# A change to a kernel

A Trainium2 kernel in Tile. Each change is traced through the code before it is run; then its result is given, and at the end why.

## The inputs

From the reference program:

~~~python
D_MODEL = 1024
BATCH = 1
SEQ = 1024
DEPTH = 2
DEC_BATCH = 8
DEC_SEQ = 8
PAST_LEN = 1024
PAGE_SIZE = 128
N_MIXERS = 2
N_NSA_LAYERS = (DEPTH + 1) // 2
N_DIFF_LAYERS = DEPTH // 2
NSA_HEADS = 16
NSA_KV_HEADS = 2
NSA_HEAD_DIM = D_MODEL // NSA_HEADS
NSA_GROUP = NSA_HEADS // NSA_KV_HEADS
CMP_BLOCK = 32
CMP_STRIDE = 16
CMP_HIDDEN = 4 * NSA_HEAD_DIM
SEL_BLOCK = 64
SEL_TOPK = 16
WINDOW = 512
NSA_IN = NSA_HEADS * NSA_HEAD_DIM + 6 * NSA_KV_HEADS * NSA_HEAD_DIM + 3 * NSA_HEADS
DIFF_HEADS = 8
DIFF_DIM = D_MODEL // (2 * DIFF_HEADS)
DIFF_IN = 3 * D_MODEL
D_FF = 4 * D_MODEL
Q_BLOCK = 128
ROPE_THETA = 10000.0
EPS = 1e-6
NEG = -1e30
FORCE = 1e6
kernel_name = "nsa_diffattn_hybrid_step"
_drawn_inputs = setup_inputs
def setup_inputs(seed: int = 0) -> dict:
    key = jax.random.key(seed)
    ks = jax.random.split(key, 24)
    nrm = jax.random.normal
    f32 = jnp.float32
    n_pages = PAST_LEN // PAGE_SIZE
    n_used = DEC_BATCH * n_pages
    n_pool = n_used + n_used // 4
    perm = jax.random.permutation(ks[0], n_pool)
    page_table = perm[:n_used].reshape(DEC_BATCH, n_pages).astype(jnp.int32)
    Hk, dh = NSA_KV_HEADS, NSA_HEAD_DIM
    return {
        "x_prompt": nrm(ks[1], (BATCH, SEQ, D_MODEL), f32),
        "x_sample": nrm(ks[2], (DEC_BATCH, DEC_SEQ, D_MODEL), f32),
        "cache_nsa_cmp": nrm(ks[3], (N_NSA_LAYERS, n_pool, PAGE_SIZE, 2, Hk, dh), f32),
        "cache_nsa_sel": nrm(ks[4], (N_NSA_LAYERS, n_pool, PAGE_SIZE, 2, Hk, dh), f32),
        "state_nsa_win": nrm(ks[5], (N_NSA_LAYERS, DEC_BATCH, min(WINDOW, PAST_LEN), 2, Hk, dh), f32),
        "cache_diff_kv": nrm(ks[6], (N_DIFF_LAYERS, n_pool, PAGE_SIZE, 2, DIFF_HEADS, 2 * DIFF_DIM), f32),
        "page_table": page_table,
        "norm_mix": 1.0 + 0.02 * nrm(ks[7], (DEPTH, D_MODEL), f32),
        "norm_mlp": 1.0 + 0.02 * nrm(ks[8], (DEPTH, D_MODEL), f32),
        "norm_final": 1.0 + 0.02 * nrm(ks[9], (D_MODEL,), f32),
        "nsa_w_in": nrm(ks[10], (N_NSA_LAYERS, D_MODEL, NSA_IN), f32) * D_MODEL ** -0.5,
        "nsa_cmp_pe": 0.1 * nrm(ks[11], (N_NSA_LAYERS, 2, CMP_BLOCK, dh), f32),
        "nsa_cmp_w1": nrm(ks[12], (N_NSA_LAYERS, 2, CMP_BLOCK * dh, CMP_HIDDEN), f32) * (CMP_BLOCK * dh) ** -0.5,
        "nsa_cmp_w2": nrm(ks[13], (N_NSA_LAYERS, 2, CMP_HIDDEN, dh), f32) * CMP_HIDDEN ** -0.5,
        "nsa_w_out": nrm(ks[14], (N_NSA_LAYERS, NSA_HEADS * dh, D_MODEL), f32) * (NSA_HEADS * dh) ** -0.5,
        "diff_w_in": nrm(ks[15], (N_DIFF_LAYERS, D_MODEL, DIFF_IN), f32) * D_MODEL ** -0.5,
        "diff_lambda": 0.1 * nrm(ks[16], (N_DIFF_LAYERS, 4, DIFF_DIM), f32),
        "diff_subnorm": 1.0 + 0.02 * nrm(ks[17], (N_DIFF_LAYERS, 2 * DIFF_DIM), f32),
        "diff_w_out": nrm(ks[18], (N_DIFF_LAYERS, D_MODEL, D_MODEL), f32) * D_MODEL ** -0.5,
        "mlp_w_up": nrm(ks[19], (DEPTH, D_MODEL, D_FF), f32) * D_MODEL ** -0.5,
        "mlp_w_down": nrm(ks[20], (DEPTH, D_FF, D_MODEL), f32) * D_FF ** -0.5,
    }
def setup_inputs(seed=0):
    import zlib
    import numpy as np
    out = dict(_drawn_inputs(seed))
    spreads = {}
    factors = {'norm_mix': 2.776, 'norm_final': 2.848, 'diff_subnorm': 7.243}
    for name, (base, spread) in spreads.items():
        noise = np.random.default_rng([zlib.crc32(name.encode()), seed]).standard_normal(out[name].shape)
        drawn = base * np.exp(spread * noise) if base else spread * noise
        out[name] = __import__('jax').numpy.asarray(drawn.astype(out[name].dtype))
    for name, factor in factors.items():
        out[name] = (out[name] * factor).astype(out[name].dtype)
    return out
~~~

## The kernel

This version passes the check below. Parts that the changes do not touch are left out, as marked.

~~~python
import math
from contextlib import ExitStack
import numpy as np
import concourse.bass as bass
import concourse.tile as tile
from concourse import mybir
F32 = mybir.dt.float32
F32R = mybir.dt.float32r
BF = mybir.dt.bfloat16
I32 = mybir.dt.int32
AF = mybir.ActivationFunctionType
OP = mybir.AluOpType
# ... lines 13 to 15 left out
T = 1088
NP = 1024
# ... lines 18 to 21 left out
TRB, SB, AVB, KTB, KTT, VTB, VLAG, WTB, PLAG, PB, SEND = 3, 3, 2, 6, 4, 4, 5, 4, 6, 4, 0.92
# ... lines 23 to 27 left out
class Pool:
    def __init__(self, pool):
        self.pool = pool
    def __call__(self, name, shape, dt=F32, bufs=None):
        if bufs is None:
# ... lines 33 to 42 left out
def run(gen):
    for _ in gen:
        pass
def stagger(gens):
    order = [(t + (i + 0.5) * d / n, k) for k, (t, d, n, _) in enumerate(gens) for i in range(n)]
    for _, k in sorted(order):
        next(gens[k][3], None)
    for g in gens:
        run(g[3])
class Step:
# ... lines 53 to 62 left out
    def pool(self, ctx, bufs=1, space=None, side=None):
        self.n_pool += 1
        kw = {"reuse_waits": "tile"} if space is None else {"space": space, "reuse_waits": "tile"}
        if side is not None:
            kw["side"] = side
        return Pool(ctx.enter_context(self.tc.tile_pool(name=f"p{self.n_pool}", bufs=bufs, **kw)))
# ... lines 69 to 81 left out
    def tr(self, out, x, n):
        return self.nc.tensor.transpose(out, x, self.ident[:n, :n])
    def rsqrt(self, pool, y, m):
# ... lines 85 to 88 left out
        for _ in range(3):
# ... lines 90 to 92 left out
    def pages(self, b):
# ... lines 94 to 97 left out
        if len(self.page_dmas) >= 12:
            with self.tc.issue_after(self.page_dmas[-12].ins):
# ... lines 100 to 107 left out
    def setup(self, ctx):
# ... lines 109 to 112 left out
        self.zq = self.dram("zq", [T, 1024])
        self.zkv = self.dram("zkv", [T, 768])
        self.zg = self.dram("zg", [64, 48])
        self.zq2 = [self.dram(f"zq2{i}", [T, 512]) for i in range(2)]
# ... lines 117 to 129 left out
        self.x_saved = self.dram("x_saved", [128, 8, T])
    def new_x(self, ctx):
        self.xT = self.pool(ctx, side="right")("xT", [128, 8, T])
    def new_w(self, ctx):
        self.wp = self.pool(ctx, bufs=2, side="right")
# ... lines 135 to 137 left out
    def new_h(self, ctx):
        hp = self.pool(ctx, side="right")
        self.hh = hp("hh", [128, 8, T], F32R)
        self.hl = hp("hl", [128, 8, T], F32R)
        self.acc = hp("acc", [128, T])
# ... lines 143 to 145 left out
    def new_o(self, ctx):
        self.op = self.pool(ctx, bufs=9)
        return [self.op("oT", [128, T]) for _ in range(8)]
# ... lines 149 to 162 left out
        ps = pp("tr", [128, 4, 128])[:, 0, 0:32]
        self.tr(ps, rows, 32)
        nc.vector.tensor_copy(self.gam.rearrange("p (l i) k -> p i l k", i=2), ps.rearrange("p (i l k) -> p i l k", i=2, l=2))
    def load_x(self, sp, pp, t, ssq):
# ... lines 167 to 175 left out
        for half in range(2):
            ks = slice(half * 4, half * 4 + 4)
            ps = pp("tr", [128, 4, 128])[:, :, :n]
            for i in range(4):
                kt = 4 * half + i
                self.tr(ps[:, i, :], xt[:n, kt * 128:(kt + 1) * 128], n)
# ... lines 182 to 193 left out
        nc.vector.tensor_reduce(ssq[:n, t:t + 1], part[:n], AX.X, OP.add)
    def feed(self, sq, gi, kt, c0, c1):
        nc = self.nc
        x = self.xT[:, kt, c0:c1]
        if gi is not None:
            g = self.gam[:, gi, kt:kt + 1]
            h = self.hh[:, kt, c0:c1]
            nc.scalar.activation(h, x, AF.Copy, scale=g)
            nc.vector.scalar_tensor_tensor(self.hl[:, kt, c0:c1], x, g, h.bitcast(F32), op0=OP.mult, op1=OP.subtract)
        a = self.acc[:, c0:c1]
        if kt == 0:
# ... lines 205 to 209 left out
        eng = nc.vector if kt == 7 else eng
# ... lines 211 to 225 left out
        ps = self.pp(tag, [128, 512], bufs=4)
# ... lines 227 to 243 left out
    def in_proj(self, w, chunks, evac, load=False):
        nc = self.nc
        with ExitStack() as ctx:
            lp, fp, sp, wp = (self.pool(ctx) for _ in range(4))
# ... lines 248 to 252 left out
            for c0, c1 in chunks:
                nw = c1 - c0
                whs, wls = [], []
                for kt in range(0, 8, 2):
                    raw = self.raw().rearrange("p (k c) -> p k c", k=2)
                    nc.sync.dma_start(raw[:, :, :nw], w[kt * 128:(kt + 2) * 128, c0:c1].rearrange("(k p) c -> p k c", p=128))
                    for i in range(2):
                        first = not load and c0 == chunks[0][0] and kt == 0
# ... lines 261 to 271 left out
                for t in range(NT) if c0 != chunks[-1][0] else (8, *range(8)):
# ... lines 273 to 279 left out
                    for kt in range(8):
                        o = ps[:n, :nw]
                        self.mm(o, self.hh[:, kt, ts], whs[kt][:, :nw], kt == 0, False)
                        self.mm(o, self.hh[:, kt, ts], wls[kt][:, :nw], False, False)
                        self.mm(o, self.hl[:, kt, ts], whs[kt][:, :nw], False, kt == 7)
                    evac(sp, t, n, c0, ps[:n, :nw])
                load = False
    def nsa_in(self):
# ... lines 288 to 293 left out
        def evac(sp, t, n, c0, ps):
            rs = slice(t * 128, t * 128 + n)
            rt = (self.r8 if c0 < 1024 else self.rn)[:n, t:t + 1]
            st = sp("st", [128, 512], bufs=3)
            w = ps.shape[-1]
            wz = min(w, 512) if c0 != 1536 else 256
            nc.scalar.activation(st[:n, :wz], ps[:, :wz], AF.Copy, scale=rt)
            tab = self.rope_t[:, t, :]
            if c0 < 1024:
                ro = sp("ro", [128, 512], bufs=3)
                self.rope(sp, ro[:n], st[:n], tab, n, 8, "")
                nc.sync.dma_start(self.zq[rs, c0:c0 + 512], ro[:n])
                with self.tc.issue_after(self.x_in.ins):
# ... lines 307 to 312 left out
            if c0 == 1024:
                self.rope(sp, st[:n, 256:384], st[:n, 256:384], tab, n, 2, "k")
                nc.sync.dma_start(flat(o_cmp[i])[lr, :], st[:n, 0:256])
                nc.sync.dma_start(flat(o_sel[i])[lr, :], st[:n, 256:512])
                nc.sync.dma_start(self.zkv[rs, 0:512], st[:n])
                return
            self.rope(sp, st[:n, 0:128], st[:n, 0:128], tab, n, 2, "k")
            self.x_in = nc.sync.dma_start(self.zkv[rs, 512:768], st[:n, 0:256])
            if 4 <= t < 8:
                nc.sync.dma_start(flat(o_win[0])[(t - 4) * 128:(t - 3) * 128, :], st[:n, 0:256])
            elif t == 8:
                ow = o_win[1][0].rearrange("b t e h d -> b t (e h d)")
                for b in range(8):
                    nc.sync.dma_start(ow[b, 504:512, :], st[b * 8:b * 8 + 8, 0:256])
# ... lines 327 to 333 left out
    def rows(self, b, e, split=False):
        nc, io = self.nc, self.io
        cache = io["cache_nsa_cmp"][0].rearrange("n (r q) e h d -> n r q e h d", q=2)
        zc = self.zkv[0:NP, 0:256].rearrange("(r q) (e x) -> r q e x", q=2, e=2)
# ... lines 338 to 357 left out
    def compress(self, keep, keep_s, side, n_side):
# ... lines 359 to 364 left out
        with ExitStack() as ctx:
            xe = [self.pool(ctx), None]
            wa = self.pool(ctx)
            wps = [self.pool(ctx, bufs=2) for _ in range(2)]
            kp, sp, xo, cp, xe[1] = (self.pool(ctx) for _ in range(5))
# ... lines 370 to 373 left out
            W, st = {}, {}
            def weights(e):
                W[e] = [[], []]
                for j in range(0, 16, 4):
                    raw = self.early.pop(("w", e, j), None)
                    if raw is None:
# ... lines 380 to 397 left out
            def gather(e, half, hs=(0, 1)):
                ns = 4 + half
                n = ns * 64
                X = st.setdefault((e, half), {})
                for h in hs:
                    xp, bufs = (xo, 2) if half else (xe[h], 1)
                    X[h] = [xp(f"x{x}", [128, 8, 322], F32R, bufs=bufs) for x in "hl"]
                    for x in X[h]:
                        self.gathered = nc.gpsimd.memset(x[:, :, n:min(n + 4, 322)].bitcast(F32), 0.0)
                if half == 0:
                    if 0 in hs:
                        pe = self.pe = sp("pe", [128, 16], bufs=2)
                        nc.sync.dma_start(pe, io["nsa_cmp_pe"][0, e].rearrange("(j q) d -> (q d) j", q=2))
                    pv = self.pe.rearrange("p (a j) -> p j a", a=2)
                    for h in hs:
                        xh, xl = X[h]
                        self.hi("a", xh[:, :, n:n + 2], pv)
                        self.lo("v", xl[:, :, n:n + 2], pv, xh[:, :, n:n + 2])
                for s in range(ns):
                    b = 4 * half + s
                    tl = self.early.get((b, e))
                    if tl is None:
                        nat = self.rows(b, e)
                        tl = cp("cp", [128, 4, 2, 2, 64], bufs=2)
                        for q in range(2):
                            self.hi("pv"[q], tl[:, :, :, q, :], nat[:, :, q, :].rearrange("p i (h d) -> p i h d", h=2))
                    cs = slice(s * 64, s * 64 + 64)
                    for h in hs:
                        ps = trp("trc", [128, 4, 128])
                        for i in range(4):
                            self.tr(ps[:, i, :], tl[:, i, h].rearrange("p q d -> p (q d)"), 128)
                        pv = ps.rearrange("p i (n j) -> p j (i n)", j=8)
                        self.hi("a", X[h][0][:, :, cs], pv)
                        self.lo("v", X[h][1][:, :, cs], pv, X[h][0][:, :, cs])
                    yield
            def hidden(e, half):
                w1h, w1l, w2h, w2l, bias = W[e]
                w = 258 if half == 0 else 320
                for h in range(2):
                    xh, xl = st[e, half][h]
# ... lines 438 to 472 left out
                    self.hi("a", kcn[e][:, 2 * half:2 * half + 2, hs], ps[:, 0:2, :])
                    if half:
                        self.hi("a", kcn[0][:64, 4, hs] if e == 0 else self.vcp[:64, hs], ps[:64, 2, :])
                    yield
            def keys():
                kr = self.natp("nat", [128, 4, 2, 128]).rearrange("p a b c -> p (a b) c")
                for i in range(5):
                    n = 128 if i < 4 else 64
                    self.rope(sp, kr[:n, i, :], kcn[0][:n, i, :], ropec, n, 2, "c")
                yield
                ps = trp("trc", [128, 4, 128])
                for i in range(4):
                    self.tr(ps[:, i, :], kr[:, i, :], 128)
                self.hi("a", kcT, ps.rearrange("p a b -> p (a b)"))
                ps = trp("trc", [128, 64])
                self.tr(ps, kr[:64, 4, :], 64)
                self.hi("a", self.kcpT, ps)
# ... lines 490 to 496 stand in the diff
            stagger(gens)
    def qk_prep(self, ps, base, hi, lo, hi2=None):
        src = ps[base:base + 64]
        self.hi("a", hi, src)
        if hi2 is not None:
            self.hi("p", hi2, hi.bitcast(F32))
        self.lo("v", lo, src, hi)
    def prompt_keys(self, kp, sp, tr):
        nc, io = self.nc, self.io
        cmN = self.cmN = kp("cmN", [128, 8, 64], BF)
        tmp = sp("qn", [128, 8, 128], bufs=1).rearrange("p a b -> p (a b)")
        nc.sync.dma_start(tmp[:, 0:512], io["c_cn"])
        nc.vector.tensor_copy(cmN.rearrange("p a b -> p (a b)"), tmp[:, 0:512])
        vis = kp("vis", [128, 1])
        nc.vector.tensor_reduce(vis, cmN[:, 0, :], AX.X, OP.max)
        nc.vector.tensor_scalar(vis, vis, 0.0, None, op0=OP.is_equal)
# ... lines 513 to 515 left out
        A, B, V = self.A, self.B, self.V = {}, {}, {0: self.vcp}
        for br in (1, 2):
            src = self.zkv[0:NP, br * 256:br * 256 + 256].rearrange("(t p) c -> p t c", p=128)
            kn = sp("qn", [128, 8, 128], bufs=1)
            nc.sync.dma_start(kn, src[:, :, 0:128])
            V[br] = kp(f"V{br}", [128, 8, 128])
            nc.sync.dma_start(V[br], src[:, :, 128:256])
            for k in range(2):
                A[br, k] = kp(f"A{br}{k}", [128, off[br] + NP], F32R)
                B[br, k] = kp(f"B{br}{k}", [128, off[br] + NP], F32R)
                nc.gpsimd.memset(B[br, k][64 - k * 64:128 - k * 64].bitcast(F32), 0.0)
            pieces = [(None, 0)] if br == 1 else []
            for q, o in pieces + [(0, off[br]), (1, off[br] + 512)]:
                if q is None:
                    ps, n = self.kcpT, 64
                else:
                    ps, n = tr([128, 512]), 512
                    for i in range(4):
                        self.tr(ps[:, i * 128:i * 128 + 128], kn[:, 4 * q + i, :], 128)
                for k in range(2):
                    ks = slice(k * 64, k * 64 + 64)
                    a = A[br, k][:, o:o + n]
                    self.qk_prep(ps, k * 64, a[ks], B[br, k][ks, o:o + n], a[64 - k * 64:128 - k * 64])
                yield
    def nsa_prompt(self, oT):
        nc, io = self.nc, self.io
        cmN, A, B, V = self.cmN, self.A, self.B, self.V
        with ExitStack() as ctx:
# ... lines 544 to 546 left out
            st = {}
            def prep(p):
                k = p // 4
                X = [(sp if p % 2 else qp)("X", [128, NP], F32R, bufs=2) for _ in range(2)]
                st[p] = X
                qn = qp("qn", [128, 8, 128])
                last = nc.sync.dma_start(qn, self.zq[0:NP, p * 128:p * 128 + 128].rearrange("(t p) c -> p t c", p=128))
                with self.tc.issue_after(last.ins):
                    nc.sync.dma_start(io["o7"][0, p, 0:504], io["state_nsa_win"][0, p, 8:512])
                for g in range(2):
                    cs = slice(g * 512, g * 512 + 512)
                    ps = trp("tr", [128, 512]) if p else Sp("S", [128, 1024])[:, 0:512]
                    for i in range(4):
                        self.tr(ps[:, i * 128:i * 128 + 128], qn[:, 4 * g + i, :], 128)
                    for s in range(2):
                        self.qk_prep(ps, s * 64, X[s][k * 64:k * 64 + 64, cs], X[s][64 - k * 64:128 - k * 64, cs])
                        yield
            def score(p, i, s):
                k = p // 4
                X = st[p][s]
# ... lines 567 to 569 left out
                P = sp("P", [128, 64 + 1024 + 640], bufs=6)
# ... lines 571 to 580 left out
                for pieces in tiles:
                    S = Sp("S", [128, 1024])
                    ops, parts = ([], []), []
                    for br, c0, c1, o in pieces:
                        a0 = c0 + (j0 * 128 if br == 2 else 0)
                        for x0, x1 in ((o, min(o + c1 - c0, 512)), (max(o, 512), o + c1 - c0)):
                            if x0 < x1:
                                ks_ = slice(a0 + x0 - o, a0 + x1 - o)
                                ops[x0 // 512].append((x0, X[:, qs], A[br, k][:, ks_]))
                                ops[x0 // 512].append((x0, X[:, qs], B[br, k][:, ks_]))
# ... lines 591 to 603 left out
                    for br, x, _ in parts:
                        nc.vector.tensor_reduce(nm[:, br:br + 1], x, AX.X, OP.max, negate=True)
                    yield
                    for br, x, c in parts:
                        nc.scalar.activation(P[:, c:c + x.shape[1]], x, AF.Exp, bias=nm[:, br:br + 1],
                                             accum_out=l[:, br:br + 1])
                    if pieces is not tiles[-1]:
# ... lines 611 to 613 left out
                for br, c0, c1 in ((0, 0, 64), (1, 64, 64 + w1), (2, 64 + w1, 64 + w1 + w2)):
                    nc.gpsimd.tensor_scalar(P[:, c0:c1], P[:, c0:c1], l[:, br:br + 1], g[:, br:br + 1],
                                            op0=OP.mult, op1=OP.mult)
                st[p, i, s] = P, w1, j0
# ... lines 618 to 621 left out
            def values(p, i):
                k = p // 4
                ks = slice(k * 64, k * 64 + 64)
                P, w1, j0 = zip(*(st[p, i, s] for s in range(2)))
# ... lines 626 to 630 left out
                PT = sp("PT", [128, 14, 2, 128], bufs=2)
                for x0 in range(-(nb % 2), nb, 2):
                    xs = range(max(x0, 0), x0 + 2)
                    ps = trp("tr", [128, 2, 2, 128])
                    for x in xs:
                        for s in range(2):
                            o = blocks[x][0]
                            last = self.tr(ps[:, x - xs[0], s], P[s][:, o:o + 128], 128)
                    self.n_p += 1
                    self.hi("va"[self.n_p % 2], PT[:, xs[0]:x0 + 2], ps[:, 0:len(xs)])
                    yield
                av = avp("av", [128, 128])
                with self.tc.issue_after(last.ins):
                    for x in range(nb - 1, -1, -1):
                        for s in range(2):
                            self.mm(av[s * 64:s * 64 + 64], blocks[x][1], PT[:, x, s], x == nb - 1, x == 0)
                yield
                nc.vector.tensor_copy(oT[p][:, i * 128:i * 128 + 128], av)
                yield
            units = [(p, i) for p in range(8) for i in (0, 7, 1, 6, 2, 5, 3, 4)]
            gens = [(-1, 1, 4, prep(0))] + [(8 * p + 0.5, 7, 4, prep(p + 1)) for p in range(7)]
            for u, (p, i) in enumerate(units):
                ng = (i + 1 + min(i + 1, 5) + 2) // 2
                gens.append((u, 1, 4 if i < 3 else 8, scores(p, i)))
                gens.append((u + 1.2, 1.2, ng + 2, values(p, i)))
            stagger(gens)
    def out_proj(self, w, oT, gi, last=None):
        nc = self.nc
        with ExitStack() as ctx:
            sps = [self.pool(ctx, bufs=n) for n in (KA, 8 - KA)]
            oh, ol = [], []
            def split(k0, k1):
                for kt in range(k0, k1):
                    oh.append(sps[kt // KA]("oh", [128, T], F32R))
                    ol.append(self.op("oT", [128, T], F32R))
                    for c0, c1 in CH:
                        self.hi("a", oh[kt][:, c0:c1], oT[kt][:, c0:c1])
                        self.lo("p" if c0 == 512 else "v", ol[kt][:, c0:c1], oT[kt][:, c0:c1], oh[kt][:, c0:c1])
            def sq():
                return nc.vector, self.pp("up", [128, 512], bufs=4)
            def part(o, k0, k1, c0, c1):
                for kt in range(k0, k1):
                    self.mm(o, wh[:, kt], oh[kt][:, c0:c1], kt == 0, False)
                    self.mm(o, wh[:, kt], ol[kt][:, c0:c1], False, False)
                    self.mm(o, wl[:, kt], oh[kt][:, c0:c1], False, kt == 7)
            split(0, KA)
            for dt in range(8):
                wh, wl = self.weights(w[:, dt * 128:dt * 128 + 128])
                os = [self.pp("dn", [128, 512], bufs=4)[:, :c1 - c0] for c0, c1 in CH] if dt == 0 else []
                if dt == 0:
                    for o, (c0, c1) in zip(os, CH):
                        part(o, 0, KA, c0, c1)
                    if last is not None:
                        last(self.pool(ctx), lambda: self.pp("up", [128, 512], bufs=4))
# ... lines 685 to 715 left out
    def sample_begin(self, kp, pp, tag):
# ... lines 717 to 719 left out
        with self.tc.issue_after(self.gathered.ins):
# ... lines 721 to 726 left out
        with self.tc.issue_after(self.gathered.ins):
            nc.gpsimd.memset(Q, 0.0)
        qn = self.wp("ur", [128, 8, 128]).rearrange("p a b -> p (a b)")[0:64]
        nc.sync.dma_start(qn, self.zq[NP:T, :])
# ... lines 731 to 743 left out
        nc.sync.dma_start(kvn, self.zkv[NP:T, 256:768].rearrange("t (r c) -> t r c", r=2))
        KN = self.KN = kp("KN", [128, 2, 64])
        ps = pp(tag, [128, 2, 64], bufs=2)
# ... lines 747 to 750 left out
        ps = pp(tag, [128, 8, 64], bufs=2)
# ... lines 752 to 757 left out
        nc.vector.tensor_reduce(m8, ps[:, :, 0:63], AX.X, OP.max)
# ... lines 759 to 762 left out
        nc.vector.tensor_reduce(l8, pc, AX.X, OP.add)
# ... lines 764 to 774 left out
        ps = pp(tag, [128, 8, 16], bufs=2)
# ... lines 776 to 780 left out
        ps = pp(tag, [128, 8, 16], bufs=2)
# ... lines 782 to 787 left out
        nc.vector.tensor_reduce(st8[:, 2], v, AX.X, OP.min)
        nc.vector.tensor_tensor(d14, v, st8[:, 2].unsqueeze(2).to_broadcast([128, 8, 14]), OP.is_equal)
        nc.vector.tensor_tensor(d14, d14, ji, OP.mult)
        nc.vector.tensor_reduce(st8[:, 3], d14, AX.X, OP.max)
# ... lines 792 to 798 left out
    def nsa_sample(self, oT, side, n_side):
        nc, io = self.nc, self.io
        winb, gr, Q, kvn, KN, PC, drop = self.winb, self.gr, self.Q, self.kvn, self.KN, self.PC, self.drop
        with ExitStack() as ctx:
# ... lines 803 to 806 left out
            def tr(shape):
                nonlocal n_tr
                n_tr += 1
                return trs[n_tr % 3 > 0]("tr", shape)
            cache = io["cache_nsa_sel"][0].rearrange("n p e h d -> n p (e h d)")
            win = io["state_nsa_win"][0].rearrange("b (t p) e h d -> b p t (e h d)", p=128)
            st = {}
            def scores(b):
                P = sp("P", [128, 1664], bufs=3)
                ml = sp("ml", [128, 4], bufs=3)
                kvs = []
                st[b] = P, kvs
# ... lines 819 to 821 left out
                for br, c in ((0, 1024), (1, 1600)):
                    nc.vector.tensor_tensor(P[:, c:c + 64], o[:, br], self.s_new[:, b], OP.add)
                yield
                for g in (2, 0, 1):
# ... lines 826 to 835 left out
                    KT = sp("KT", [128, 512], bufs=3)
                    self.hi("a", KT, ps)
                    yield
                    S = Sp("S", [128, 512])
                    self.mm(S, Q[:, b], KT, True, g < 2)
                    if g < 2:
                        nc.vector.tensor_tensor(P[:, g * 512:g * 512 + 512].rearrange("p (s k) -> p s k", k=64),
                                                S.rearrange("p (s k) -> p s k", k=64),
                                                drop[:, b, 8 * g:8 * g + 8].unsqueeze(2).to_broadcast([128, 8, 64]), OP.add)
                    else:
                        self.mm(S[:, 0:8], self.identb, winb, False, True)
                        self.hi("a", P[:, 1088:1600], S)
                    for x, c0, c1 in ((1, 1088, 1664),) if g == 2 else ((0, 0, 1088),) if g == 1 else ():
                        nc.vector.tensor_reduce(ml[:, x:x + 1], P[:, c0:c1], AX.X, OP.max, negate=True)
                        nc.scalar.activation(P[:, c0:c1], P[:, c0:c1], AF.Exp, bias=ml[:, x:x + 1],
                                             accum_out=ml[:, 2 + x:3 + x])
                        nc.vector.reciprocal(ml[:, 2 + x:3 + x], ml[:, 2 + x:3 + x])
                        nc.gpsimd.tensor_scalar(P[:, c0:c1], P[:, c0:c1], ml[:, 2 + x:3 + x], gr[:, b, 1 + x:2 + x],
                                                op0=OP.mult, op1=OP.mult)
                    yield
            def values(b):
                P, (win_kv, kv0, kv1) = st[b]
# ... lines 858 to 863 left out
                for g, part in enumerate(new + full):
                    nk = 128 if g else 64
                    ps = tr([128, 4, 128])
                    for x, (c, _) in enumerate(part):
                        self.tr(ps[:nk, x], P[:, c:c + nk], 128)
                    PT = sp("PT", [128, 4, 128], bufs=4)
                    self.hi("av"[g % 2], PT[:nk, 0:len(part)], ps[:nk, 0:len(part)])
                    yield
                    ops = [(v, PT[:nk, x]) for x, (_, v) in enumerate(part)]
# ... lines 873 to 880 left out
                c0 = NP + b * 8
                for k in range(2):
                    src = av[k * 64:k * 64 + 64].rearrange("d (p s t) -> d s p t", s=2, t=8)
                    for s in range(2):
                        for i in range(4):
                            self.hi("av"[s], oT[4 * k + i][s * 64:s * 64 + 64, c0:c0 + 8], src[:, s, i])
            stagger([(b, 1, 7, scores(b)) for b in range(8)] + [(b + 1.5, 1, 8, values(b)) for b in range(8)]
                    + [(3, 5, n_side, side(sp, tr))])
    def mlp(self, l, gi=None, out=False):
# ... lines 890 to 892 left out
        with ExitStack() as ctx:
            ep, sp = self.pool(ctx), self.pools(ctx)
            rb = ep("rb", [128, T])
# ... lines 896 to 904 left out
            def up(f):
                wh, wl = self.weights(wu[:, f * 128:f * 128 + 128])
                uh = sp("xh", [128, T], F32R, bufs=3)
                ul = sp("xl", [128, T], F32R, bufs=3)
                for c0, c1 in CH:
                    w = c1 - c0
                    ps = pp("up", [128, 512], bufs=4)
                    for kt in range(8):
                        self.mm(ps[:, :w], wh[:, kt], hh[:, kt, c0:c1], kt == 0, False)
                        self.mm(ps[:, :w], wh[:, kt], hl[:, kt, c0:c1], False, False)
                        self.mm(ps[:, :w], wl[:, kt], hh[:, kt, c0:c1], False, kt == 7)
# ... lines 916 to 972 left out
    def diff_in(self):
        nc, io = self.nc, self.io
        okv = [o.rearrange("l b t e h d -> (l b t) e (h d)") for o in (io["o8"], io["o9"])]
        def evac(sp, t, n, c0, ps):
# ... lines 977 to 979 left out
            st = sp("st", [128, 512], bufs=3)
            nc.scalar.activation(st[:n], ps, AF.Copy, scale=(self.r8 if c0 < 1024 else self.rn)[:n, t:t + 1])
            i, lr = (0, rs) if t < 8 else (1, slice(0, 64))
            if c0 >= 2048:
                nc.sync.dma_start(okv[i][lr, 1, c0 - 2048:c0 - 1536], st[:n])
                return
            ro = sp("ro", [128, 512], bufs=3)
            self.rope(sp, ro[:n], st[:n], self.rope_t[:, t, :], n, 8, "")
# ... lines 988 to 992 left out
    def diff_lambda(self, kp, sp):
# ... lines 994 to 996 left out
        nc.sync.dma_start(self.fsub, io["diff_subnorm"].rearrange("l e -> e l"))
        nc.vector.tensor_scalar(self.fsub, self.fsub, 1.0 - LAM_INIT, None, op0=OP.mult)
        lf = sp("WT", [128, 4, 128], bufs=WTB)[:, :, 0:64]
        nc.sync.dma_start(lf, io["diff_lambda"].to_broadcast([128, 4, 64]))
        e = kp("le", [128, 2])
        nc.vector.tensor_tensor(lf[:, 0::2, :], lf[:, 0::2, :], lf[:, 1::2, :], OP.mult)
        nc.vector.tensor_reduce(e, lf[:, 0::2, :], AX.X, OP.add)
        nc.scalar.activation(e, e, AF.Exp)
        nc.vector.tensor_tensor(self.nlam, e[:, 1:2], e[:, 0:1], OP.subtract)
        nc.vector.tensor_scalar(self.nlam, self.nlam, -LAM_INIT, None, op0=OP.add)
    def rms(self, sp, ssq):
        m = sp("sm", list(ssq.shape), bufs=2)
        self.nc.vector.tensor_scalar(m, ssq, 1.0 / 128, EPS, op0=OP.mult, op1=OP.add)
        y = sp("sy", list(ssq.shape), bufs=2)
        self.rsqrt(sp, y, m)
        return y
# ... lines 1013 to 1019 stand in the diff
            m = max(t + d for t, d, _, _ in sample)
            n *= SEND
            stagger(prompt + [(t * n / m, d * n / m, k, g) for t, d, k, g in sample])
    def diff_prompt(self, oT):
        nc, io = self.nc, self.io
        kp, sp, pp = self.dp["late"], self.dp["prompt"], self.pp
        fac = kp("fac", [128, 2])
        kv = io["o8"][0, 0].rearrange("(t p) e h d -> p t e h d", p=128)
# ... lines 1028 to 1043 stand in the diff
                    nc.gpsimd.memset(B[c][64 - c * 64:128 - c * 64].bitcast(F32), 0.0)
            V = sp("V", [128, 8, 128], bufs=2)
            kn, qn = (self.dp["kn"]("kn", [128, 8, 128], bufs=2) for _ in range(2))
            nc.sync.dma_start(kn, kv[:, :, 0, h])
            nc.sync.dma_start(qn, self.zq2[h // 4][0:NP, h % 4 * 128:h % 4 * 128 + 128].rearrange("(t p) c -> p t c", p=128))
            nc.sync.dma_start(V, kv[:, :, 1, h])
            st[h] = (X, A, B, V, self.res("hssq", [128, 8], bufs=2))
            for g in range(2):
                cs = slice(g * 512, g * 512 + 512)
                for src in (kn, qn):
                    ps = tr()
                    for i in range(4):
                        self.tr(ps[:, i * 128:i * 128 + 128], src[:, 4 * g + i, :], 128)
                    for c in range(2):
                        r0, r1 = slice(c * 64, c * 64 + 64), slice(64 - c * 64, 128 - c * 64)
                        if src is kn:
                            self.qk_prep(ps, c * 64, A[c][r0, cs], B[c][r0, cs], A[c][r1, cs])
                        else:
                            self.qk_prep(ps, c * 64, X[c][r0, cs], X[c][r1, cs])
                        yield
        def scores(h, i):
            X, A, B = st[h][0:3]
# ... lines 1066 to 1070 left out
            P = []
            for c in range(2):
                P.append(sp("P", [128, 1024], bufs=PB))
                for n, (b0, b1) in enumerate(banks):
                    S = pp("S", [128, 512], bufs=SB)
                    o = S[:, 0:b1 - b0]
                    self.mm(o, X[c][:, qs], A[c][:, b0:b1], True, False)
                    self.mm(o, X[c][:, qs], B[c][:, b0:b1], False, b1 < w)
                    if b1 == w:
                        self.mm(S[:, w - 128 - b0:w - b0], self.identb, self.masks[:, 0, :], False, True)
                    nc.vector.tensor_reduce(nm[:, n, c:c + 1], o, AX.X, OP.max, negate=True)
                    nc.scalar.activation(P[c][:, b0:b1], o, AF.Exp, bias=nm[:, n, c:c + 1], accum_out=l[:, n, c:c + 1])
# ... lines 1083 to 1096 left out
            for n, (b0, b1) in enumerate(banks):
                nc.gpsimd.tensor_scalar(P[0][:, b0:b1], P[0][:, b0:b1], e[:, n, 0:1], 0.0, op0=OP.mult, op1=OP.add)
                nc.vector.scalar_tensor_tensor(P[0][:, b0:b1], P[1][:, b0:b1], e[:, n, 1:2], P[0][:, b0:b1],
                                               op0=OP.mult, op1=OP.add)
            st[h, i] = P[0]
            yield
        def values(h, i):
            V, ssq = st[h][3:]
            W = st[h, i]
# ... lines 1106 to 1116 left out
                self.mm(av, WT[j // 4][:, j % 4], V[:, j], j == 0, j == i)
                if j % 4 == 3:
                    yield
            nc.vector.tensor_copy(oT[h][:, i * 128:i * 128 + 128], av)
            sq = sp("sq", [128, 128], bufs=2)
            nc.scalar.activation(sq, av, AF.Square, accum_out=ssq[:, i:i + 1])
            yield
        def fin(h, sp=sp, tr=tr):
            oh = oT[h][:, 0:NP].rearrange("p (i e) -> p i e", i=8)
            y = self.rms(sp, st[h][4])
            for g in range(2):
                gs = slice(4 * g, 4 * g + 4)
                nc.gpsimd.tensor_tensor(oh[:, gs], oh[:, gs], y[:, gs].unsqueeze(2).to_broadcast([128, 4, 128]), OP.mult)
            yield
            for g in range(2):
                ps = tr()
                for i in range(4):
# ... lines 1134 to 1140 stand in the diff
                gens.append((t + 2, 40, 8, prep(h + 1)))
            for i in (7, 0, 6, 1, 5, 2, 4, 3):
                gens.append((t, i + 2, 3 if i < 4 else 5, scores(h, i)))
                gens.append((t + i + PLAG, i + 2, 6, values(h, i)))
                t += i + 2
            if h < 7:
                gens.append((t + FLAG, 4, 3, fin(h)))
        self.last = lambda sp, tr: run(fin(7, sp, tr))
        return gens
    def diff_sample(self, oT):
        nc, io = self.nc, self.io
        cache = io["cache_diff_kv"][0].rearrange("n p e h d -> n p e (h d)")
        new = io["o9"][0].rearrange("b t e h d -> (b t) e (h d)")
        kp, sp, pp = self.dp["const"], self.dp["sample"], self.pp
        kt_pool, KT_pool = self.dp["kt"], self.dp["KT"]
        self.sample_consts(kp)
        oS = kp("oS", [128, 512])
# ... lines 1158 to 1163 left out
        st = {}
        def tr():
            return self.trp("tr", [128, 512], bufs=TRB)
        def begin():
            nc.vector.scalar_tensor_tensor(fac, self.s_comp[:, 1:2], self.nlam, self.s_comp[:, 0:1],
                                           op0=OP.mult, op1=OP.add)
            qn = kt_pool("kt", [64, 1024], bufs=KTB)
            for i in range(2):
                nc.sync.dma_start(qn[:, i * 512:i * 512 + 512], self.zq2[i][NP:T, :])
            kn = kt_pool("kt", [64, 1024], bufs=KTB)
            nc.sync.dma_start(kn, new[:, 0])
            nc.sync.dma_start(VN[0:64], new[:, 1])
            nc.gpsimd.memset(VN[64:128], 0.0)
            for x in PN:
                nc.gpsimd.memset(x[64:128], 0.0)
            for dst, src in ((qT, qn), (KN, kn)):
                ps = tr()
                for h in range(8):
                    self.tr(ps[:, h * 64:h * 64 + 64], src[:, h * 128:h * 128 + 128], 64)
                self.hi("a", dst, ps)
            for j in range(2):
                nc.gpsimd.memset(Qz[j], 0.0)
            yield
        def cluster(c, KT=None, P=None):
# ... lines 1188 to 1190 left out
            if KT is not None:
                o = tr()[:, 0:320]
                with ExitStack() as order:
                    order.enter_context(self.tc.high_priority())
                    for par in (1, 0):
                        for q in (3, 2, 1, 0):
                            h, qs = 2 * q + par, slice(32 * q, 32 * q + 32)
                            x = nc.tensor.matmul(o[qs, 0:256], Q[:, h], KT[2 * par + h // 4][:, h % 4 // 2, :],
                                                 start=par == 1, stop=g > 0 and par == 0)
                            if first is None:
                                first = x
                                order.enter_context(self.tc.issue_after(first.ins))
                            if g == 0:
                                self.mm(o[qs, 256:320], Q[:, h], KN[:, h * 64:h * 64 + 64], False, par == 0)
            n = 2 * (c - VLAG)
            if n >= 0:
                b1, pg = n // 8, n % 8
                P1, m, PT = st[b1]
# ... lines 1209 to 1217 left out
                with ExitStack() as order:
                    if first is not None:
                        order.enter_context(self.tc.issue_after(first.ins))
                    order.enter_context(self.tc.high_priority())
                    for i, v in enumerate(vs):
                        w = PT[(pg + i) // 4]
# ... lines 1224 to 1227 left out
            if KT is not None:
                self.hi("a", P[:, g * 256:g * 256 + 256], o[:, 0:256])
                if g == 0:
                    nc.vector.tensor_tensor(P[:, 1024:1088], o[:, 256:320], self.s_new[:, b], OP.add)
# ... lines 1232 to 1245 left out
        def unit(b):
            Q = Qz[b % 2]
            for c in range(2):
                for par in range(2):
                    rs = slice(c * 64, c * 64 + 64)
                    x = par * 16 + c * 8
                    src = qT[rs].rearrange("p (h a b t) -> p h a b t", h=4, a=2, b=8)[:, :, par, b, :]
                    self.hi("p", Q[rs, par::2, x:x + 8], src)
            P = sp("Ps", [128, 1088], bufs=2)
            yield
            for g in range(4):
                kt = [kt_pool("kt", [128, 1024], bufs=KTB) for _ in range(2)]
                for i in range(2):
                    self.page_dma(kt[i], self.page(cache, b, 2 * g + i).rearrange("n p e x -> (n p) e x")[:, 0, :])
                KT = []
                for par in range(2):
                    for h in (par, par + 4):
                        KT.append(KT_pool("KT", [128, 2, 256], bufs=KTT))
# ... lines 1264 to 1272 stand in the diff
            m = sp("m", [128, 4], bufs=3)
            nc.vector.tensor_reduce(m[:, 0:1], P, AX.X, OP.max, negate=True)
# ... lines 1275 to 1292 stand in the diff
        def end():
            sq = kt_pool("kt", [128, 1024], bufs=KTB)
            nc.scalar.activation(sq[:, 0:512], oS, AF.Square)
            ps = tr()
            for i in range(4):
                self.mm(ps[:, i:i + 1], sq[:, i * 128:i * 128 + 128], self.ones[:, 0:1])
            y = self.rms(sp, ps[:, 0:4])
            ps = tr()
            for i in range(4):
                dg = KT_pool("KT", [128, 2, 256], bufs=KTT)[:, 0, 0:128]
                nc.vector.tensor_scalar(dg, self.ident, y[:, i:i + 1], None, op0=OP.mult)
                self.mm(ps[:, i * 128:i * 128 + 128], self.ones, dg)
            for h in range(8):
# ... lines 1306 to 1313 stand in the diff
        self.setup(ctx)
        cw = ExitStack()
        self.new_w(cw)
        cx = ExitStack()
        with ExitStack() as c1:
            keep = self.pool(c1)
            with ExitStack() as c2:
                self.natp = self.pool(c2, bufs=4, side="right")
                with ExitStack() as c3:
                    self.new_h(c3)
                    self.nsa_in()
                keep_s = self.pool(c2, side="right")
                self.compress(keep, keep_s, lambda pp, tag: self.sample_begin(keep_s, pp, tag), 6)
                oT = self.new_o(c1)
                ck = ExitStack()
                kp = self.pool(ck)
                self.nsa_sample(oT, lambda sp, tr: self.prompt_keys(kp, sp, tr), 6)
            self.nsa_prompt(oT)
            ck.close()
            self.new_x(cx)
            self.new_h(cx)
            cp = ExitStack()
            self.new_pp(cp, ("dn", "up"))
            self.out_proj(io["nsa_w_out"][0], oT, 1)
        self.mlp(0, gi=2)
        cp.close()
        self.diff_in()
        cx.close()
        cw.close()
# ... lines 1343 to 1351 stand in the diff
def constants():
    f = np.float32
    i = np.arange(128)
    r, c = i[:, None], i[None, :]
    t = lambda m: np.where(m, f(NEG), f(0))
    mats = np.concatenate([np.eye(128, dtype=f), t(c > r), t(c <= r)], 1).astype(f)
    def rope(pos):
        inv = (10000.0 ** (-np.arange(32) / 32)).astype(f)
        ang = (pos.astype(f)[:, None] * inv[None, :]).astype(f).astype(np.float64)
        cos, sin = np.cos(ang).astype(f), np.sin(ang).astype(f)
        return np.concatenate([cos, cos, -sin, sin], 1)
    pos = np.zeros((NT, 128), np.int64)
    for k in range(8):
        pos[k] = 128 * k + i
    pos[8] = 1024 + i % 8
    rp = np.stack([rope(p) for p in pos], 1)
    ropec = rope(16 * (i % 64))
# ... lines 1369 to 1391 left out
def kernel(**inputs):
# ... lines 1393 to 1404 left out
    with tile.TileContext(nc, schedule_with_timeline_sim=True) as tc:
        with ExitStack() as ctx:
            Step(tc, io).run(ctx)
    r = run_bass_kernel_spmd(nc, [arrays], core_ids=[0])
    return tuple(r.results[0][f"out_{i}_dram"] for i in range(len(_OUTS)))
~~~

## The check

Each version is built for the chip and then run in the instruction-level simulator with its race detector on. The run must end, and the outputs must be finite and agree with the reference within bounds. A version can fail by a data race, a semaphore race, a deadlock, NaN or inf, wrong values, a read of memory that it has not written, or a refusal by the build. The simulator fills memory that was never written with NaN and refuses most reads of bytes that still belong to an earlier tile. Tile gives a tile its slot at its first write; tiles of one tag take their slots in the order in which the code first writes them, while other ready work may be reordered; a deadlock over slots is found when the kernel is built.

## Change 1, to the kernel above

~~~diff
--- before.py
+++ after.py
@@ -490,7 +490,9 @@
             gens = [(-1.1, 0.5, 5, weights(0)), (1, 1, 5, weights(1)), (2.1, 0.3, 2, keys()), (3.0, 0.6, n_side, side(trp, "trc"))]
             for u, (e, half) in enumerate(((0, 0), (0, 1), (1, 0), (1, 1))):
                 if u == 0:
-                    gens += [(-1, 0.9, 4, gather(0, 0, (0,))), (-0.1, 0.5, 4, gather(0, 0, (1,)))]
+                    with self.tc.high_priority():
+                        run(gather(0, 0, (0,)))
+                    gens += [(-0.1, 0.5, 4, gather(0, 0, (1,)))]
                 else:
                     gens.append((u - 1, 1, 4 + half, gather(e, half)))
                 gens.append((u, 1, 20, hidden(e, half)))
@@ -1013,7 +1015,7 @@
     def diff_attn(self, oT):
         with ExitStack() as ctx:
             self.pp, self.trp = (self.pool(ctx, space=PSUM) for _ in range(2))
-            self.dp = {name: self.pool(ctx) for name in ("const", "KT", "prompt", "late", "kt", "kn", "sample")}
+            self.dp = {name: self.pool(ctx) for name in ("const", "KT", "kt", "sample", "prompt", "late", "kn", "keys")}
             prompt = self.diff_prompt(oT)
             sample = self.diff_sample(oT)
             n = max(t + d for t, d, _, _ in prompt)
@@ -1028,16 +1030,16 @@
         st = {}
         def tr():
             return self.trp("tr", [128, 512], bufs=TRB)
-        Bs = [[kp("B00", [128, NP], F32R), self.op("oT", [128, T], F32R)[:, 0:NP]],
-              [kp("B10", [128, NP], F32R), kp("B11", [128, NP], F32R)]]
+        Bs = [[kp("B00", [128, NP], F32R), kp("B01", [128, NP], F32R)],
+              [kp("B10", [128, NP], F32R), self.op("oT", [128, T], F32R)[:, 0:NP]]]
         def begin():
             self.diff_lambda(kp, sp)
             nc.vector.memset(fac[:, 0:1], 1.0)
             nc.vector.tensor_copy(fac[:, 1:2], self.nlam)
             yield
         def prep(h):
-            X = [sp("X", [128, NP], F32R, bufs=4) for _ in range(2)]
-            A = [sp("A", [128, NP], F32R, bufs=4) for _ in range(2)]
+            X = [self.dp["keys"]("X", [128, NP], F32R, bufs=4) for _ in range(2)]
+            A = [self.dp["keys"]("A", [128, NP], F32R, bufs=4) for _ in range(2)]
             B = Bs[h % 2]
             for c in range(2):
                 if h < 2:
@@ -1134,7 +1136,9 @@
                     self.tr(ps[:, i * 128:i * 128 + 128], oh[:, 4 * g + i], 128)
                 nc.scalar.activation(oT[h][:, g * 512:g * 512 + 512], ps, AF.Copy, scale=self.fsub)
                 yield
-        gens = [(-2, 2, 8, prep(0)), (-0.8, 0.1, 1, begin())]
+        with self.tc.high_priority():
+            run(prep(0))
+        gens = [(-0.8, 0.1, 1, begin())]
         t = 0
         for h in range(8):
             if h < 7:
@@ -1264,9 +1268,11 @@
                         ps = tr()
                         for n, x in enumerate((h, h + 2)):
                             for i in range(2):
-                                self.tr(ps[:, n * 256 + i * 128:n * 256 + i * 128 + 128],
-                                        kt[i][:, x * 128:x * 128 + 128], 128)
+                                last = self.tr(ps[:, n * 256 + i * 128:n * 256 + i * 128 + 128],
+                                               kt[i][:, x * 128:x * 128 + 128], 128)
                         self.hi("va"[h // 4], KT[-1].rearrange("p a b -> p (a b)"), ps)
+                        if b > 0 and g == 0 and len(KT) == 4:
+                            turn(b - 1, last)
                         yield
                 cluster(4 * b + g, KT, P)
                 yield
@@ -1275,18 +1281,22 @@
             nc.scalar.activation(P, P, AF.Exp, bias=m[:, 0:1], accum_out=m[:, 1:2])
             nc.vector.reciprocal(m[:, 2:3], m[:, 1:2])
             nc.vector.tensor_tensor(m[:, 3:4], m[:, 2:3], fac, OP.mult)
+            st[b] = P, m, []
             yield
-            PT = []
-            st[b] = P, m, PT
+        def turn(b, after):
+            P, m, PT = st[b]
             for c0 in (0, 512, 1024):
                 n, k = (128, 4) if c0 < 1024 else (64, 1)
                 ps = tr()
                 PT.append(sp("PT", [128, 512], bufs=3) if c0 < 1024 else PN[b % 2])
-                for i in range(k):
-                    self.tr(ps[:n, i * 128:i * 128 + 128], P[:, c0 + i * 128:c0 + i * 128 + n], 128)
+                with ExitStack() as order:
+                    if after is not None:
+                        order.enter_context(self.tc.issue_after(after.ins))
+                    for i in range(k):
+                        self.tr(ps[:n, i * 128:i * 128 + 128], P[:, c0 + i * 128:c0 + i * 128 + n], 128)
                 self.hi("a", PT[-1][:n, 0:k * 128], ps[:n, :k * 128])
-                yield
         def tail():
+            turn(7, None)
             for c in range(32, 32 + VLAG):
                 cluster(c)
                 yield
@@ -1306,8 +1316,8 @@
                 cs = slice(h * 64, h * 64 + 64)
                 nc.vector.scalar_tensor_tensor(oT[h][:, NP:T], oS[:, cs], self.fsub, ps[:, cs], op0=OP.mult, op1=OP.mult)
             yield
-        gens = [(-0.02, 0.01, 1, begin()), (8, 1, VLAG, tail()), (9.1, 0.1, 1, end())]
-        gens += [(b, 1, 25, unit(b)) for b in range(8)]
+        gens = [(0.05, 0.01, 1, begin()), (8, 1, VLAG, tail()), (9.1, 0.1, 1, end())]
+        gens += [(b, 1, 22, unit(b)) for b in range(8)]
         return gens
     def run(self, ctx):
         nc, io = self.nc, self.io
@@ -1343,9 +1353,9 @@
         with ExitStack() as c1:
             oT = self.new_o(c1)
             self.diff_attn(oT)
+            self.new_h(ctx)
+            self.new_w(ctx)
             self.new_x(ctx)
-            self.new_w(ctx)
-            self.new_h(ctx)
             self.new_pp(ctx, ("dn", "up"))
             self.out_proj(io["diff_w_out"][0], oT, 3, self.last)
         self.mlp(1, out=True)
~~~

### Trace

1. Diff in order.
 (a) `compress`: `gather(0, 0, (0,))` is drained under `high_priority()` before `stagger`; it touches `x*`, `pe`, `nat` and PSUM tag `trc`.
 (b) `diff_attn`: the pools are reordered and a `keys` pool is added.
 (c) `Bs`: the spare `oT` tile moves from `Bs[0][1]` to `Bs[1][1]`. Tags `X` and `A` move to `keys`.
 (d) `diff_prompt`: `prep(0)` is drained first; its `(-2, 2, 8, ...)` entry goes.
 (e) `unit`: `last` is kept, and `turn(b - 1, last)` is called at g=0 after the fourth `KT`.
 (f) The transposes of `P` move into `turn`, with no yields; `tail` calls `turn(7, None)`.
 (g) Sample `gens`: `begin()` moves from -0.02 to 0.05, and the unit count from 25 to 22.
 (h) `run`: the order of `new_h`, `new_w`, `new_x` changes.

2. (a) Does `gather(0,0,(0,))` need something from `weights(0)`? Its printed body reads `self.early`, `rows`, `pe` and identity transposes; `W` is read only in `hidden`. The second gather, h=1, reads `self.pe`, which is assigned under `if 0 in hs` in the first. `X = st.setdefault((e, half), {})` is shared, so `st[0,0]` holds both h before `hidden(0,0)`. `self.gathered` is set by each memset and read later by `sample_begin`, from position 3.0. How `weights` and `rows` use slots is partly left out. On the printed lines, no consumer moves ahead of its producer.

3. (b) Does every name in use exist? `const`, `KT`, `kt`, `sample`, `prompt`, `late`, `kn`, `keys` cover all printed `self.dp[...]` lookups. `X` and `A` keep `bufs=4`: two tiles per head, so two heads live. Tile bytes are unchanged; only the placement differs. The total cannot be formed from the printed lines, but the growth is B01 (4096 B) exchanged for B11 (4096 B), which is zero.

4. (c) Could the moved ninth `oT` slot deadlock? `new_o` gives `bufs=9`: eight outputs plus one B. B11 is first written by the memset of `prep(1)` and last read by head 7's scores. `out_proj` then asks for `ol[0]`, which can take B11's slot once head 7's scores finish; those do not wait on `out_proj`. `ol[1]` can take the slot of `oT[0]` after its `hi` and `lo`. No cycle is seen. For both B tiles of a pair, `if h < 2` still clears the half that the `qk_prep` calls never write; `Bs[1][1]` has its complement rows cleared at h=1.

5. (d) Does `prep(0)` read anything that `begin` of `diff_prompt` writes? That `begin` writes `nlam` and `fac`; `prep` reads `kv`, `zq2` and writes X, A, B, V. It does not. `prep(0)` ends before `scores(0, 7)` at t=0, so `st[0]` is present.

6. (e, f) Does the yield count match, and is `st[b]` set before `turn`? One unit yields once after `P`, then 4 groups × (4 + 1) = 20, then one after `st[b] = P, m, []`: 22, equal to the new constant. Unit b yields item 21 at b + 21.5/22 = b + 0.977. Unit b+1 reaches its fourth `KT` on its fifth `next`, at b + 1 + 4.5/22 = b + 1.205. So `st[b]` exists.

 `cluster(4b)` looks back VLAG = 5, so unit 0's values start at c=5; `turn(0)` runs inside unit 1 before c=4. At c=4, n = -2 and no values run. For the last unit, `tail` calls `turn(7, None)` before `cluster(32)`, where n=54, b1=6, pg=6; b1=7 first comes at c=33. `PT` has three slots: at `turn(1)` before c=8, the old `PT[0]` (pages 0 to 3) has its last use at c=6, so two old plus two new fit with that one released.

 `issue_after` points from an earlier transpose to later ones on the same engine, so its edge runs forward.

7. (g) `begin` in `diff_sample` is the producer of `qT`: `for dst, src in ((qT, qn), (KN, kn)):` ... `self.hi("a", dst, ps)`, and of the zeros: `nc.gpsimd.memset(Qz[j], 0.0)`. `unit(b)` before its first yield runs `src = qT[rs]...` and `self.hi("p", Q[rs, par::2, x:x + 8], src)`. Is `begin` still traced before `unit(0)`?

 `stagger` sorts by `t + (i + 0.5) * d / n`. Before the change: `begin` at -0.02 + 0.005 = -0.015; `unit(0)`, n=25, at 0.5/25 = 0.02. The producer came first. After: `begin` at 0.05 + 0.5 × 0.01 = 0.055; `unit(0)`, n=22, first at 0.5/22 = 0.0227, second at 1.5/22 = 0.0682. So the first `next` of `unit(0)` comes ahead of `begin`.

 Could the rescaling in `diff_attn` restore the order? It maps `t` to `t * n / m` and `d` to `d * n / m` with one positive factor, so both positions scale alike. It does not.

8. Does anything else write `qT` earlier? In the printed code only `begin` does. Lines 1158 to 1163 are left out; they lie where the sample tiles are declared, and the later `begin` fill of `qT` would be the only meaningful data. Dependencies follow the traced order, so a read traced before the write has no producer to wait on. The four copies of unit 0 therefore read `qT` while no bytes of it have been written.

 A second effect follows: `begin` then runs the memset over `Qz[0]` and `Qz[1]`, after unit 0 placed its query there. Unit 0's `cluster(0)`, later, would multiply by a zeroed `Q`. Even with a benign read, batch 0 would lose its scores.

 Middle trip: `unit(1)` first runs at 1.0227, after `begin`, so it reads written bytes. Last: `unit(7)` at 7.0227, likewise.

9. (h) `new_h`, `new_w`, `new_x` are all entered on `ctx` after `diff_attn` closes its pools. No later printed close depends on their relative order. It alters right-side addresses only, with reuse tracked by tile.

10. Weighing: the other hunks close on their lines. The order in step 7 is certain on every schedule, because it is fixed while the program is traced. `unit(0)` is expected to read the `qT` tile before its first write, which should be met as an unwritten read ahead of any NaN or wrong value downstream.

Verdict before the run: it reads memory that it has not written, or goes out of bounds (chance of passing: 4 in 100).

### Result

The version read memory that it had not written, or went out of bounds.

~~~text
RuntimeError: Attempt to read data for sbuf tensor qT_22787 (id: 1604) accessed memory that's potentially conflicting with
  - wh_22024 (line 34, 
~~~

## Trying a fix

Steps 7 and 8 found this: `qT_22787` (id 1604) is read before `begin` writes it, so its bytes still conflict with the earlier `wh_22024`; the message is cut after "line 34". A repair must put `begin` below 0.0227 while keeping its start positive.

~~~diff
--- before.py
+++ after.py
@@ -1317,5 +1317,5 @@
                 nc.vector.scalar_tensor_tensor(oT[h][:, NP:T], oS[:, cs], self.fsub, ps[:, cs], op0=OP.mult, op1=OP.mult)
             yield
-        gens = [(0.05, 0.01, 1, begin()), (8, 1, VLAG, tail()), (9.1, 0.1, 1, end())]
+        gens = [(0.01, 0.01, 1, begin()), (8, 1, VLAG, tail()), (9.1, 0.1, 1, end())]
         gens += [(b, 1, 22, unit(b)) for b in range(8)]
         return gens
~~~

`begin` now sorts at 0.01 + 0.005 = 0.015, ahead of 0.0227 for `unit(0)`, and one positive factor scales both. `qT` and both memsets of `Qz` then precede the query copies. The prompt's `begin`, at -0.75, still writes `nlam` earlier. The count of 22 and the total space do not change. What remains is a fault hidden behind the first one, in `turn` or in the rearranged pools; the printed slot counts show none. Chance of passing: 86 in 100.

The patched version passed the check.

The run confirms that tracing `begin()` before `unit(0)` removes the refusal; the patched version was not run on a chip. The patch cures the fault and gives up most of the later start, 0.01 in place of 0.05. The cause says "A repair must put `begin` below 0.0227", but starting the units later, with `tail()` still behind `unit(7)`, would serve too. Nor does the cure need a positive start: the order of `begin()` and `unit(0)` asks only that `begin()` sorts first, as it did at -0.02. No run tested another hunk alone.

## Why change 1 failed

Of the writes of its tile, a read waits only on those traced before it, and in the sample part the sort key `t + (i + 0.5) * d / n` in `stagger` fixes that order. Before the change, the start of -0.02 kept `begin()` ahead of the first item of every unit.

A chip would be harmed (not run): the copies take foreign bytes, then `nc.gpsimd.memset(Qz[j], 0.0)` wipes unit 0's query before `cluster(0)` reads it.

The trace in hindsight. The forecast before the first run was right. Steps 7 and 8 decided it, and they hold. The second fault in step 8, `begin` zeroing unit 0's `Qz`, is real by the code and absent from the patched version, where `begin()` precedes `unit(0)`. The patched version keeps the other hunks and passes with them together, so the doubts about the pool order, the moved `oT` slot and `turn` did not show in this check. Step 2 rested partly on left-out lines of `weights` and `rows`, and step 8 on left-out lines near the sample tiles' declarations.

To carry over. When a change moves the position or the item count of generators that a sort interleaves, recompute, for each tile they share, the position of the item that writes it and of the first item that reads it, since the traced order decides which read has a writer.
